# A change to a kernel

A Trainium2 kernel in raw Bass. Each change is traced through the code before it is run; then its result is given, and at the end why.

## The inputs

From the reference program:

~~~python
D_MODEL = 2048
BATCH = 1
SEQ = 256
DEPTH = 1
PLE_DIM = 256
MIX_WIDTH = D_MODEL
LRU_WIDTH = MIX_WIDTH // 2
LRU_BLOCKS = 16
LRU_BLOCK_DIM = LRU_WIDTH // LRU_BLOCKS
CONV_WIDTH = 4
LRU_C = 8.0
HEAD_DIM = 64
N_HEADS = (MIX_WIDTH - LRU_WIDTH) // HEAD_DIM
N_KV = 4
HEADS_PER_KV = N_HEADS // N_KV
KV_W = N_KV * HEAD_DIM
CMP_LEN = 32
CMP_STRIDE = 16
CMP_HIDDEN = 256
SEL_BLOCK = 64
N_SELECT = 16
N_LOCAL_FORCED = 2
WINDOW = 512
Q_BLOCK = 128
SEL_Q_CHUNK = 32
N_BUCKETS = 32
MAX_DISTANCE = 128
D_FF = 4 * D_MODEL
NORM_EPS = 1e-6
NEG_INF = -1e30
FORCE_SCORE = 1e4
IN_SIZES = (LRU_WIDTH, LRU_WIDTH, N_HEADS * HEAD_DIM, KV_W, KV_W, KV_W, KV_W, KV_W, KV_W, 3 * N_HEADS)
IN_DIM = sum(IN_SIZES)
SPLIT_POINTS = tuple(int(v) for v in np.cumsum(IN_SIZES)[:-1])
D_MIX = D_MODEL
MLSTM_WIDTH = D_MIX // 2
MLSTM_HEADS = 4
MLSTM_HEAD_DIM = MLSTM_WIDTH // MLSTM_HEADS
MLSTM_CHUNK = 128
S5_WIDTH = D_MIX - MLSTM_WIDTH
S5_GROUP = 16
S5_GROUPS = S5_WIDTH // S5_GROUP
def setup_inputs(seed=0):
    out = dict(first_inputs(seed))
    for name, value in second_inputs(seed + 1).items():
        if name != "x":
            out[name + "_2"] = value
    return out
def setup_inputs(seed=0):
    import zlib
    import numpy as np
    out = dict(_drawn_inputs(seed))
    spreads = {}
    factors = {'lru_ba': 8.0,
     'lru_bx': 7.535,
     'cmp_pe_k': 4.124,
     's5_lambda_re_2': 64.0,
     's5_lambda_im_2': 29.616,
     's5_log_dt_2': 35.8,
     's5_b_re_2': 39.456,
     's5_b_im_2': 40.736,
     's5_c_re_2': 39.72,
     's5_c_im_2': 37.76}
    for name, (base, spread) in spreads.items():
        noise = np.random.default_rng([zlib.crc32(name.encode()), seed]).standard_normal(out[name].shape)
        drawn = base * np.exp(spread * noise) if base else spread * noise
        out[name] = __import__('jax').numpy.asarray(drawn.astype(out[name].dtype))
    for name, factor in factors.items():
        out[name] = (out[name] * factor).astype(out[name].dtype)
    return out
~~~

## The kernel

This version passes the check below. Parts that the changes do not touch are left out, as marked.

~~~python
from collections import namedtuple
from contextlib import ExitStack
import math
import numpy as np
import concourse.bass as bass
from concourse import mybir
F32 = mybir.dt.float32
F32R = mybir.dt.float32r
BF16 = mybir.dt.bfloat16
U32 = mybir.dt.uint32
ALU = mybir.AluOpType
ACT = mybir.ActivationFunctionType
AX = mybir.AxisListType
P = 128
SEQ = 256
TT = SEQ // P
# ... lines 17 to 21 left out
NH = 16
NKV = 4
REP = NH // NKV
CMP_LEN, CMP_STRIDE = 32, 16
NCMP = (SEQ - CMP_LEN) // CMP_STRIDE + 1
# ... lines 27 to 37 left out
HALF = UNIT // 2
# ... lines 39 to 63 left out
        self.steps, self.raised, self.now = steps, {}, None
    def up(self, signal=None):
        s = self.steps if signal is None else signal
        self.raised[s.name] = self.raised.get(s.name, 0) + 1
        self.now = s, self.raised[s.name]
        return s, 1
def build(nc, A, out):
    with ExitStack() as ctx:
# ... lines 72 to 87 left out
        work = sb("work", P, 1536)
# ... lines 89 to 91 left out
        psum = ctx.enter_context(nc.psum_tensor("psum", [P, 8, 512], F32))
# ... lines 93 to 118 left out
        def flat(v):
            return v.rearrange("p a b -> p (a b)")
# ... lines 121 to 124 left out
        unit_done = sem("unit_done")
# ... lines 126 to 133 left out
        params_in, small_in, rel_stored, bias_in, later_in, params2_in = (
            sem(n) for n in "params_in small_in rel_stored bias_in later_in params2_in".split())
# ... lines 136 to 139 left out
        small_copied, small_turned, windows_made, gates_made, hid_made, compress_mm, compressed = (
            sem(n) for n in "small_copied small_turned windows_made gates_made hid_made compress_mm compressed".split())
        cmp_scored, cmp_biased, cmp_shifted, cmp_exp, scored0, scored1, biased0, biased1, neg_max, exp_done, weights_made = (
            sem(n) for n in "cmp_scored cmp_biased cmp_shifted cmp_exp scored0 scored1 biased0 biased1 neg_max exp_done weights_made".split())
        p0_scaled, p1_scaled, turned0, turned1, turn_out_act, turn_out_dve, pv_mm, attn_y = (
            sem(n) for n in "p0_scaled p1_scaled turned0 turned1 turn_out_act turn_out_dve pv_mm attn_y".split())
# ... lines 146 to 177 left out
        def group(parts, by, ring=THREE):
# ... lines 179 to 189 left out
            g = Group(parts=parts, banks=banks, before=[past.of for past in before], of=(by, evictions[by]),
# ... lines 191 to 200 left out
        def evicted(g):
            return evicted_by(g.of)
# ... lines 203 to 222 left out
        g_q = pairs_of(A["w_in"], 16, 8, "dve")
        n_gates = plan(A["w_gates"], KT * 3 * NH)
        n_cmp = [[[plan(A["cmp_w1"][w, f][:, c * HALF:(c + 1) * HALF], split=False) for c in range(2)] for f in range(2)]
# ... lines 226 to 256 left out
        def raw_free(n):
            return lo_ready[n] if units[n][2] else (unit_done, n + 1)
# ... lines 259 to 261 left out
        half_taken = [evicted(g) for g in groups if g.half is not None]
# ... lines 263 to 274 left out
        def end_of(g):
            return unit_done, g.units[-1] + 1
# ... lines 277 to 282 left out
        k_sel, k_win = cut(mix1, 6144, NKV, SEQ), cut(mix1, 7168, NKV, SEQ)
        k_cmp, v_cmp = (cut(mix1, 8192 + 1024 * i, NKV, SEQ)[0:HEAD] for i in range(2))
        bias = cut(mix1, 10240, NH, SEQ)
        bias_cmp = cut(mix1, 14336, TT, NCMP, NH)
# ... lines 287 to 293 left out
        hot_cmp = cut(mix1, temp, TT * NCMP, P)[0:NBUCKET + 1]
# ... lines 295 to 302 left out
        vc = work[0:NCMP, 448:704].rearrange("p (g d) -> p g d", g=NKV)
        blocks = [cut(mix1, temp + 1024 * w, KT, NKV * NCMP) for w in range(2)]
        hids = [cut(mix1, temp + 2048 + 128 * w, 2, NKV * NCMP) for w in range(2)]
        gate_of = gates.rearrange("p t (h b) -> p t h b", b=3)
        cmp_ps = psum[:, 7, SEQ:SEQ + 120].rearrange("p (t h n) -> p t h n", t=TT, h=REP)
        s0 = psum[:, 2:4, 0:SEQ].rearrange("p b (a s) -> p a b s", a=2)
        s1 = psum[:, 4:6, :].rearrange("p b (a s) -> p a b s", a=2)
        def buffers(g):
            def base(a, n):
                return mix1[:, attn + 3072 * (g % 2) + a:attn + 3072 * (g % 2) + a + n]
            p0 = [base(1536 * w, 512).rearrange("p (h s) -> p h s", h=REP) for w in range(2)]
            p1 = [base(1536 * w + 512, 1024).rearrange("p (h s) -> p h s", h=REP) for w in range(2)]
            pc = work[:, 704 + 120 * (g % 2):824 + 120 * (g % 2)].rearrange("p (t h n) -> p t h n", t=TT, h=REP)
            st = work[:, 944 + 64 * (g % 2):1008 + 64 * (g % 2)]
            return p0, p1, pc, st
        def half_of(v, i):
            return v[HEAD * (i % 2):HEAD * (i % 2) + HEAD]
        def head(v, g, i):
            return half_of(v, i)[:, (REP * g + i) // 2, :]
        def turned_of(hd):
            return cut(mix1, attn + 6144 + 1024 * (hd % 2), 1024)
        def by_bank(v):
            return v.rearrange("p (a b) s -> p a b s", b=2)
# ... lines 326 to 349 left out
        (dt, sx, sth, sn_, ang, tn, em1, mag, hs, sn1, cm1, cs1, arm1, ai, den, fr, fi, phi, t0) = (
# ... lines 351 to 414 left out
        def tensor_program(t):
            summed = [0]
            def mm(o, l, r, start, stop):
                return t.matmul(o, l, r, start=start, stop=stop)
# ... lines 419 to 434 left out
            def gemm_wide(g, x, x_at=None, besides=(), squares=False):
                for past in g.before:
                    t.wait_ge(*evicted_by(past))
                for j, part_ in enumerate(g.parts):
                    o = psum[:, g.banks[j], :]
                    k_first, k_end = part_[0][1], part_[-1][1] + 8
                    for n, k0 in part_:
# ... lines 442 to 445 left out
                        for k in range(k0, k0 + 8):
# ... lines 447 to 450 left out
                            if k == k0 + 7:
                                made.then_inc(unit_done, 1)
# ... lines 453 to 459 left out
            def gemm(g, x, x_at=None, between=None):
                for j, part_ in enumerate(g.parts):
                    o = psum[:, g.banks[0], j * SEQ:(j + 1) * SEQ]
                    k_first, k_last = part_[0][1], part_[-1][1] + 7
                    for at, (n, k0) in enumerate(part_):
                        if between is not None:
                            next(between, None)
                        if n == g.units[0]:
                            for past in g.before:
                                t.wait_ge(*evicted_by(past))
# ... lines 470 to 484 left out
                        made.then_inc(unit_done, 1)
            def gemm_tokens(pair_, x, between=None):
                for g in pair_:
                    for past in g.before:
                        t.wait_ge(*evicted_by(past))
                for n, k0 in pair_[0].parts[0]:
# ... lines 491 to 498 left out
                    for tile, g in enumerate(pair_):
                        o = psum[:, g.banks[0], 0:SEQ]
                        tok = slice(tile * P, (tile + 1) * P)
# ... lines 502 to 508 left out
                    made.then_inc(unit_done, 1)
            def gemm_small(n, width, bank, count):
# ... lines 511 to 517 left out
                made.then_inc(unit_done, 1)
# ... lines 519 to 531 left out
            for i in range(TT * NCMP):
# ... lines 533 to 538 left out
                    f = 4 * hf + i
                    b = 3 + f % 2
                    t.wait_ge(lru_conv, f + 1)
                    if f == 0:
                        t.wait_ge(small_in, 16 * 7)
                    if f >= 2:
                        t.wait_ge(lru_sig, f - 1)
                    else:
                        t.wait_ge(bias_copied, 2)
                    mm(psum[:, b, 0:SEQ], lru_w[:, 0, f, :], xc[:, i, :], True, True)
                    mm(psum[:, b, SEQ:], lru_w[:, 1, f, :], xc[:, i, :], True, True).then_inc(lru_mm, 1)
                    yield
                for _ in range(LRU_STEPS - 6):
                    yield
            def both(make):
                for hf in range(2):
                    yield from make(hf)
            beside = both(lru)
            t.wait_ge(*evicted(g_u[0]))
            for tile in range(TT):
                made = tr(psum[:, 7, SEQ + tile * P:SEQ + (tile + 1) * P], rstd[:, tile * P:(tile + 1) * P])
            made.then_inc(small_turned, 1)
            for i, g in enumerate(g_gate_in):
                gemm(g, x2, between=beside if i >= 2 else None)
            for g in g_kv:
                gemm(g, x2, between=beside)
            gemm_tokens(g_v_sel, x2, beside)
            gemm_tokens(g_v_win, x2, beside)
            for _ in beside:
                pass
            def lru_sums():
                yield
                yield
                t.wait_ge(mean_made, 1)
                for i in range(4):
                    yield
                    sums(1, i == 0, i == 3)
            beside = lru_sums()
            for g in g_q:
                gemm(g, x2, between=beside)
# ... lines 579 to 588 stand in the diff
                        t.wait_ge(slot_in[n % SLOTS], 16 * (n // SLOTS + 1))
                        wk = raw[:, n % SLOTS, :].rearrange("p (k f) -> p k f", k=8)
                        for i in range(8):
                            k = 8 * c + i
                            made = mm(psum[:, b, f * 60:(f + 1) * 60], wk[:, i, :], blk[:, k, :], k == 0, k == KT - 1)
                        made.then_inc(unit_done, 1)
            t.wait_ge(hid_made, 1)
            for f in range(2):
                made = mm(psum[0:HEAD, 6, 128:188], w2_cmp[:, 0, f, :], hids[0][:, f, :], f == 0, f == 1)
            made.then_inc(compress_mm, 1)
# ... lines 599 to 605 stand in the diff
            def score_compressed(g):
                for odd in range(2):
                    if odd == 0:
# ... lines 609 to 616 stand in the diff
                        t.wait_ge(cmp_scored, 2 * g + 1)
                    for tile in range(TT):
                        for i in (odd, odd + 2):
# ... lines 620 to 637 stand in the diff
                if i == 0:
                    t.wait_ge(p0_scaled, 2 * g + 2)
                    t.wait_ge(p1_scaled, 2 * g + 2)
                for w in range(2):
                    b = 6 if w == 0 else 1
                    if hd:
                        t.wait_ge(turn_out_act if w == 0 else turn_out_dve, hd)
                    tr(psum[:, b, 0:P], p0[w][:, i, :])
                    tr(psum[:, b, P:2 * P], p1[w][:, i, 0:P])
                    tr(psum[:, b, 2 * P:3 * P], p1[w][:, i, P:SEQ])
                    tr(psum[0:NCMP, b, 3 * P:4 * P], pc[:, w, i, :]).then_inc(turned0 if w == 0 else turned1, 1)
            def weigh_values(g, i):
                hd = REP * g + i
                turned = turned_of(hd)
                t.wait_ge(turn_out_act, hd + 1)
                t.wait_ge(turn_out_dve, hd + 1)
                t.wait_ge(cmp_biased, min(g + 2, NKV))
                if hd:
                    t.wait_ge(attn_y, hd)
                o = psum[0:HEAD, 7, 0:SEQ]
                late = psum[0:HEAD, 7, P:SEQ]
                d = slice(g * HEAD, (g + 1) * HEAD)
                for w, values in enumerate((v_sel, v_win)):
                    mm(o, values[:, 0, d], turned[:, 384 * w:384 * w + 256], w == 0, False)
                    mm(late, values[:, 1, d], turned[:, 384 * w + 256:384 * w + 384], False, False)
                mm(o, vc[:, g, :], turned[0:NCMP, 768:1024], False, True).then_inc(pv_mm, 1)
# ... lines 664 to 672 stand in the diff
                yield
                for g in range(NKV):
                    for i in range(REP):
                        if g + 1 < NKV and i == 0:
                            score_compressed(g + 1)
                        if g + 1 < NKV and i < 2:
                            score(g + 1, i)
                        if i + 1 < REP:
                            turn_head(g, i + 1)
                        elif g + 1 < NKV:
                            turn_head(g + 1, 0)
                        weigh_values(g, i)
                        yield
            beside = attention()
            for i, g in enumerate(g_out0):
                gemm(g, x2, AT_LRU if i == 0 else None, beside)
            for _ in beside:
                pass
            for i, g in enumerate(g_out1):
                gemm(g, x2, AT_NSA if i == 0 else None)
                if i == 0:
                    t.wait_ge(attn_y, NH)
                    sums(4)
            t.wait_ge(mean_made, 3)
            sums_of_added(1)
            t.wait_ge(mean_made, 4)
            for c in range(MLP_CHUNKS):
                for i, g in enumerate(g_w1[c]):
                    gemm_wide(g, x2, AT_MLP if c == 0 and i == 0 else None, squares=c == 0 and i == 0)
                for i, g in enumerate(g_w2[c]):
                    gemm_wide(g, mlp_hid, AT_HID + 16 * c if i == 0 else None)
            t.wait_ge(later_in, 16)
            for c, n in enumerate(n_proj):
                if c == 1:
                    t.wait_ge(mean_made, 5)
                    sums_of_added(2)
                t.wait_ge(slot_in[n % SLOTS], 16 * (n // SLOTS + 1))
                w = raw[:, n % SLOTS, :].rearrange("p (f k j) -> p f k j", f=4, k=2)
                for f in range(0, 4, 2):
                    g = g_emb[2 * c + f // 2]
                    for past in g.before:
                        t.wait_ge(*evicted_by(past))
# ... lines 715 to 717 left out
                made.then_inc(unit_done, 1)
# ... lines 719 to 722 left out
            def s5_out(p):
# ... lines 724 to 727 left out
                for j in range(2):
# ... lines 729 to 731 left out
                    s = slice(j * SEQ, (j + 1) * SEQ)
# ... lines 733 to 735 left out
            def s5():
                def inputs(p):
# ... lines 738 to 741 left out
                    if p % 4 == 0:
                        t.wait_ge(*evicted(g_u2[p // 4]))
# ... lines 744 to 783 left out
            def mlstm():
# ... lines 785 to 807 left out
                for tile in range(TT):
                    tok = slice(tile * P, (tile + 1) * P)
# ... lines 810 to 827 left out
                for hd in range(MH):
                    vs = slice(hd * MD, (hd + 1) * MD)
# ... lines 830 to 874 left out
            def score_queries(i):
                yield
                yield
                t.wait_ge(*evicted(g_wq[i]))
# ... lines 879 to 886 left out
            def beside_units():
# ... lines 888 to 890 left out
                t.wait_ge(*evicted(g_wq[-1]))
# ... lines 892 to 924 left out
        def vector_program(v):
# ... lines 926 to 928 left out
            def ahead(n):
                while split_to[0] <= min(n + SPLITS - 1, len(units) - 1):
                    m = split_to[0]
                    split_to[0] += 1
                    if units[m][2]:
                        hi, lo = halves_of(m)
                        v.wait_ge(hi_made, turn[m] + 1)
                        v.tensor_tensor(lo, raw[:, m % SLOTS, 0:units[m][1]], hi.bitcast(F32),
                                        ALU.subtract).then_inc(*up(lo_made))
            def pass_units(g, *besides):
                for n in g.units:
                    ahead(n)
# ... lines 941 to 1005 left out
            def softplus_neg(dst, x, neg, e, z, z2, turn_):
# ... lines 1007 to 1009 left out
                v.wait_ge(minus_abs_exp, turn_)
# ... lines 1011 to 1028 left out
            def small_copy(n, width, bank, factors=None):
                ahead(n)
                v.wait_ge(unit_done, n + 1)
# ... lines 1032 to 1039 left out
            for i in range(0, KT, 2):
                low_gained(h[:, i:i + 2, :], x2, i, "norm_mix_pre", i)
                if i == 0:
                    ahead(1 - SPLITS)
                if i == 6:
                    ahead(2 - SPLITS)
# ... lines 1046 to 1054 left out
            v.tensor_copy(bias_cmp.rearrange("p a b c -> p (a b c)"),
                          psum[:, 4, 0:TT * NCMP * NH]).then_inc(*up(bias_copied))
# ... lines 1057 to 1060 left out
            def lru(hf):
# ... lines 1062 to 1085 left out
                for i in range(4):
                    s = slice(i * SEQ, (i + 1) * SEQ)
# ... lines 1088 to 1100 left out
                v.wait_ge(*end_of(g))
                times_rstd(gate_in[:, 2 * i:2 * i + 2, :], two(whole(g))).then_inc(*up(gemm_dve))
                if i == 0:
                    v.wait_ge(small_turned, 1)
                    v.tensor_copy(rstd_tok, psum[:, 7, SEQ:SEQ + 2 * P:P]).then_inc(*up())
            for i, g in enumerate(g_kv):
                pass_units(g, beside)
                v.wait_ge(*end_of(g))
                if i >= 2:
                    v.wait_ge(*evicted(g_kv[i - 2]))
                times_rstd(two(xs[:, i % 2, :]), two(whole(g))).then_inc(*up(xs_made))
            pass_units(g_v_sel[0], beside)
            pass_units(g_v_win[0], beside)
            for _ in beside:
                pass
            def windows():
                v.wait_ge(small_in, 16 * 7)
                for w, src in enumerate((k_cmp, v_cmp)):
                    v.wait_ge(*evicted(g_kv[w]))
                    v.wait_ge(*mine.now)
                    for m in range(2):
                        for par in range(2):
                            for g in range(NKV):
                                s = src[:, g, :].rearrange("p (a kk two) -> p kk two a", kk=8, two=2)
                                s = s[:, :, par, m:m + NCMP]
                                o = blocks[w][64 * par:64 * par + 64, 8 * m:8 * m + 8, g * NCMP:(g + 1) * NCMP]
                                e = pe_cmp[:, w, :].rearrange("p (m kk two) -> p m kk two", m=2, two=2)[:, m, :, par]
                                made = v.tensor_tensor(o, s, e.unsqueeze(2).broadcast_to([HEAD, 8, NCMP]), ALU.add)
                            made.then_inc(*up(windows_made))
                            yield
                root(4, MW, rstd_lru)
                yield
            beside = windows()
            for i, g in enumerate(g_q):
                pass_units(g, beside)
                v.wait_ge(*end_of(g))
                v.scalar_tensor_tensor(out=q[:, 2 * i:2 * i + 2, :], in0=two(whole(g)), scalar=HEAD ** -0.5,
                                       in1=per_token(rstd[:, :]), op0=ALU.mult, op1=ALU.mult).then_inc(*up(gemm_dve))
            for _ in beside:
                pass
# ... lines 1141 to 1152 stand in the diff
                        ahead(n)
            def shift_compressed(g):
                p0, p1, pc, st = buffers(g)
                hs = slice(REP * g, REP * g + REP)
                top = st[:, 0:8].rearrange("p (t h) -> p t h", t=TT)
                v.wait_ge(cmp_scored, 2 * g + 2)
                if g >= 2:
                    v.wait_ge(turned0, REP * (g - 1))
                    v.wait_ge(turned1, REP * (g - 1))
                else:
                    v.wait_ge(gates_made, 1)
                for tile in range(TT):
                    made = v.tensor_tensor(pc[:, tile], cmp_ps[:, tile], bias_cmp[:, tile, :, hs].rearrange("p n h -> p h n"),
                                           ALU.add)
                made.then_inc(*up(cmp_biased))
                v.wait_ge(*mine.now)
                v.tensor_reduce(top, pc, AX.X, ALU.max).then_inc(*up())
                v.wait_ge(*mine.now)
                for tile in range(TT):
                    made = v.tensor_tensor(pc[:, tile], pc[:, tile],
                                           top[:, tile].unsqueeze(2).broadcast_to([P, REP, NCMP]), ALU.subtract)
                made.then_inc(*up(cmp_shifted))
            def weigh_compressed(g):
                p0, p1, pc, st = buffers(g)
                hs = slice(REP * g, REP * g + REP)
                tot_ = st[:, 8:16].rearrange("p (t h) -> p t h", t=TT)
                v.wait_ge(cmp_exp, g + 1)
                v.tensor_reduce(tot_, pc, AX.X, ALU.add).then_inc(*up())
                v.wait_ge(*mine.now)
                v.reciprocal(tot_, tot_).then_inc(*up())
                v.wait_ge(*mine.now)
                for tile in range(TT):
                    made = v.tensor_scalar(tot_[:, tile], tot_[:, tile], con("any")[:, tile:tile + 1], None, ALU.mult)
                made.then_inc(*up())
                v.wait_ge(*mine.now)
                v.tensor_tensor(tot_, tot_, gate_of[:, :, hs, 0], ALU.mult).then_inc(*up())
                v.wait_ge(*mine.now)
                for tile in range(TT):
# ... lines 1191 to 1214 stand in the diff
                sm_ = st[:, 24 + 16 * w:32 + 16 * w]
                sm3 = sm_.rearrange("p (t h) -> p t h", t=TT)
                v.wait_ge(exp_done, 2 * g + w + 1)
                v.reciprocal(sm_, sm_).then_inc(*up())
                v.wait_ge(*mine.now)
                v.tensor_tensor(sm3, sm3, gate_of[:, :, hs, 1 + w], ALU.mult).then_inc(*up(weights_made))
                v.wait_ge(*mine.now)
                v.tensor_tensor(p0[w], p0[w], sm_[:, 0:4].unsqueeze(2).broadcast_to([P, REP, P]),
                                ALU.mult).then_inc(*up(p0_scaled))
            def turn_head(g, i):
                hd = REP * g + i
                turned = turned_of(hd)
                v.wait_ge(turned1, hd + 1)
                if hd >= 2:
                    v.wait_ge(pv_mm, hd - 1)
                v.tensor_copy(turned[:, 384:768], psum[:, 1, 0:384])
                v.tensor_copy(turned[0:NCMP, 768 + P:768 + 2 * P], psum[0:NCMP, 1, 384:512]).then_inc(*up(turn_out_dve))
            def split_heads(g):
# ... lines 1233 to 1246 stand in the diff
                yield
                for g in range(NKV):
                    for i in range(REP):
                        more = g + 1 < NKV
                        if more and i == 0:
                            shift_compressed(g + 1)
                        if more and i < 2:
                            add_bias(g + 1, i)
                        if i + 1 < REP:
                            turn_head(g, i + 1)
                        elif more:
                            turn_head(g + 1, 0)
                        if more and i < 2:
                            take_max(g + 1, i)
                        if more and i == 1:
                            weigh_compressed(g + 1)
                        if more and 1 <= i < 3:
                            weigh(g + 1, i - 1)
                        if g and i == 1:
                            split_heads(g - 1)
                        yield
                split_heads(NKV - 1)
            beside = attention()
            for g in g_out0:
                pass_units(g, beside)
            for _ in beside:
                pass
            for i, g in enumerate(g_out1):
                o, x = flat(projected_pair(2 * i)), xs[:, i % 2, :]
                pass_units(g)
                if i == 0:
                    root(4, MW)
                v.wait_ge(*end_of(g))
                times_rstd(two(x), two(whole(g))).then_inc(*up())
                v.wait_ge(*evicted(g_out0[i]))
                v.wait_ge(*mine.now)
                v.tensor_tensor(o, o, x, ALU.add).then_inc(*up(gemm_dve))
            root(1, D)
            def split_pair(i):
                low_gained(h[:, i:i + 2, :], x2, i, "norm_mlp_pre", i)
            for i in add_normed(projected_pair):
# ... lines 1288 to 1304 left out
            def s5_tables():
                yield
                p1 = 6.28125
                p2 = float(np.float32(np.round((TWO_PI - p1) * 2 ** 24) / 2 ** 24))
                p3 = TWO_PI - p1 - p2
# ... lines 1310 to 1316 left out
                for k, (part_p, base) in enumerate(((p1, sth), (p2, ang), (p3, ang))):
# ... lines 1318 to 1335 left out
                v.scalar_tensor_tensor(out=cm1, in0=hs, scalar=-2.0, in1=hs, op0=ALU.mult, op1=ALU.mult).then_inc(*up())
# ... lines 1337 to 1390 left out
            for n in n_proj:
                ahead(n)
            for i, g in enumerate(g_sig):
                e2, hh = flat(emb[:, 2 * i:2 * i + 2, :]), flat(h[:, 2 * i:2 * i + 2, :])
                pass_units(g)
                v.wait_ge(*evicted(g))
# ... lines 1397 to 1406 left out
            def s5():
                yield
                for p in range(PAIRS + 2):
# ... lines 1410 to 1413 left out
                    def scan(j):
                        v.wait_ge(*mine.now)
                        s = slice(j * SEQ, (j + 1) * SEQ)
# ... lines 1417 to 1484 left out
            def mlstm():
# ... lines 1486 to 1498 left out
                for tile in range(TT):
                    ps = psum[:, 3 + tile, :].rearrange("p (h s) -> p h s", h=MH)
                    v.wait_ge(spread_mm, tile + 1)
                    if tile == 0:
                        v.tensor_reduce(c_max[:, 0:4], ps, AX.X, ALU.max)
# ... lines 1504 to 1510 left out
                v.tensor_reduce(within_max, diag, AX.X, ALU.max).then_inc(*up())
# ... lines 1512 to 1530 left out
                for tile in range(TT):
                    cols4 = slice(MH * tile, MH * tile + MH)
# ... lines 1533 to 1565 left out
                for i in range(8):
                    tile, hd = i // MH, i % MH
                    tok = slice(tile * P, (tile + 1) * P)
# ... lines 1569 to 1600 left out
            def top16(vals, idx, src):
                a, b = slice(0, 8), slice(8, 16)
# ... lines 1603 to 1617 left out
            def routing():
# ... lines 1619 to 1641 left out
                for s in range(2):
                    for tile in range(TT):
                        for hh in range(2):
# ... lines 1645 to 1660 left out
                            v.tensor_reduce(lists[:, s, tile, hh * n:(hh + 1) * n], o, AX.X, ALU.add).then_inc(*up())
# ... lines 1662 to 1668 left out
                v.tensor_reduce(peak, bf, AX.X, ALU.add).then_inc(*up())
# ... lines 1670 to 1676 left out
            def make_hots(batch):
                at, toks = batch % 2, slice(HOTS * batch, HOTS * batch + HOTS)
# ... lines 1679 to 1769 left out
        def scalar_program(a):
# ... lines 1771 to 1774 left out
            def ahead(n):
                while split_to[0] <= min(n + SPLITS - 1, len(units) - 1):
                    m = split_to[0]
                    split_to[0] += 1
                    if units[m][2]:
                        a.wait_ge(slot_in[m % SLOTS], 16 * (m // SLOTS + 1))
                        if turn[m] >= SPLITS:
                            a.wait_ge(unit_done, split_units[turn[m] - SPLITS] + 1)
                        a.activation(halves_of(m)[0], raw[:, m % SLOTS, 0:units[m][1]], ACT.Copy).then_inc(*up(hi_made))
            def pass_units(g, *besides):
                for n in g.units:
                    ahead(n)
# ... lines 1787 to 1841 left out
            for i in range(0, KT, 2):
# ... lines 1843 to 1845 left out
                if i == 0:
                    ahead(1 - SPLITS)
                if i == 6:
                    ahead(2 - SPLITS)
# ... lines 1850 to 1862 left out
            a.activation(spl[2], spl[2], ACT.Exp).then_inc(*up(minus_abs_exp))
            def lru(hf):
                yield
                yield
                for i in range(4):
# ... lines 1868 to 1870 left out
                    a.activation(rg[:, i, :], psum[:, b, 0:SEQ], ACT.Sigmoid, bias=col("lru_ba", f))
                    a.activation(ig[:, i, :], psum[:, b, SEQ:], ACT.Sigmoid, bias=col("lru_bx", f)).then_inc(*up(lru_sig))
# ... lines 1873 to 1876 left out
                for i in range(4):
                    s = slice(4 * hf + i, 4 * hf + i + 1)
                    a.activation(th[:, i, :], rg[:, i, :], ACT.Tanh, scale=spl[0][:, s])
                yield
                for i in range(4):
                    s = slice(4 * hf + i, 4 * hf + i + 1)
                    made = a.activation(dec[:, i, :], rg[:, i, :], ACT.Exp, scale=spl[1][:, s])
# ... lines 1884 to 1893 left out
                a.wait_ge(*evicted(g_gate_in[2 * hf + 1]))
                a.activation(gt, gt, ACT.Gelu_apprx_tanh).then_inc(*up(lru_gelu))
# ... lines 1896 to 1901 left out
                src = two(src)
                d = dst.rearrange("p (a two) t -> p a two t", two=2)
                scaled[0] += 1
                a.wait_ge(xs_made, scaled[0])
                for low in range(2 if dst.shape[0] == P else 1):
                    for half in range(2):
                        made = a.activation(d[HEAD * low:HEAD * low + HEAD, :, half, :],
                                            src[HEAD * half:HEAD * half + HEAD], ACT.Copy)
                made.then_inc(*up(gemm_act))
            def to_tokens(dst, pair_, between):
                pass_units(pair_[0], between)
                a.wait_ge(*end_of(pair_[0]))
                for tile, g in enumerate(pair_):
                    a.activation(dst[:, tile, :], whole(g)[:, 0:SEQ], ACT.Copy,
                                 scale=rstd_tok[:, tile:tile + 1]).then_inc(*up(gemm_act))
            beside = both(lru)
            for i, g in enumerate(g_gate_in):
                pass_units(g, *([beside] if i >= 2 else []))
            for i, (g, dst) in enumerate(zip(g_kv, (k_cmp, v_cmp, k_sel, k_win))):
                pass_units(g, beside)
                to_groups(dst, xs[:, i % 2, :])
            to_tokens(v_sel, g_v_sel, beside)
            to_tokens(v_win, g_v_win, beside)
            for _ in beside:
                pass
            def lru_squares():
                a.wait_ge(lru_y, 2)
                for i in range(0, 8, 2):
                    yield
                    square(flat(y[:, i:i + 2, :]))
                for _ in range(4):
                    yield
                root(rstd_lru)
                yield
            beside = lru_squares()
            for g in g_q:
                pass_units(g, beside)
            for _ in beside:
                pass
            ahead(n_gates)
# ... lines 1942 to 1958 stand in the diff
                a.wait_ge(neg_max, 2 * g + w + 1)
                for tile, pr in enumerate((p0[w], p1[w])):
                    for i in range(REP):
                        j = REP * tile + i
# ... lines 1963 to 1968 stand in the diff
                a.wait_ge(turned0, hd + 1)
                if hd >= 2:
                    a.wait_ge(pv_mm, hd - 1)
                a.activation(turned[:, 0:384], psum[:, 6, 0:384], ACT.Copy)
                a.activation(turned[0:NCMP, 768:768 + P], psum[0:NCMP, 6, 384:512], ACT.Copy).then_inc(*up(turn_out_act))
            def weigh_values(g, i):
                hd = REP * g + i
                at = HEAD * (hd % 2)
                a.wait_ge(pv_mm, hd + 1)
# ... lines 1978 to 1986 stand in the diff
                yield
                for g in range(NKV):
                    for i in range(REP):
                        more = g + 1 < NKV
                        if i + 1 < REP:
                            turn_head(g, i + 1)
                        elif more:
                            turn_head(g + 1, 0)
                        weigh_values(g, i)
                        if i + 1 == REP:
                            a.wait_ge(*mine.now)
                            high_gained(y[:, 8 + 2 * g:10 + 2 * g, :], x2, 8 + 2 * g, "gnorm_nsa", 2 * g)
                        if more and i == 0:
                            exp_compressed(g + 1)
                        if more and i < 2:
                            exponentials(g + 1, i)
                        yield
            beside = attention()
            rest = iter(())
            for i, g in enumerate(g_out0):
                pass_units(g, rest, beside)
                rest = evict_beside(g, flat(projected_pair(2 * i)))
            for _ in rest:
                pass
            for _ in beside:
                pass
            a.wait_ge(*mine.now)
            for i in range(8, KT, 2):
                square(flat(y[:, i:i + 2, :]))
            for i, g in enumerate(g_out1):
                pass_units(g)
                if i == 0:
                    root()
                o = projected_pair(2 * i)
                a.wait_ge(*evicted(g))
                square(flat(o), 1)
                gained(o, o, "norm_mix_post", 2 * i)
            root()
            for i in range(0, KT, 2):
                a.wait_ge(h_added, i // 2 + 1)
# ... lines 2027 to 2035 left out
            def result_pair(o, g, norm=None, gain=None, i=0):
                take_half(g)
                yield
                if norm is not None:
                    a.wait_ge(*evicted(g))
# ... lines 2041 to 2044 left out
            def s5_tables():
                a.activation(dt, col("s5_dt", 0, ST), ACT.Exp).then_inc(*up(s5_powers))
# ... lines 2047 to 2051 left out
                a.activation(hs, ang, ACT.Sin, scale=0.5)
# ... lines 2053 to 2055 left out
                for p in range(PAIRS):
# ... lines 2057 to 2075 left out
                    a.activation(cs, cs, ACT.Identity, scale=-2.0, bias=1.0).then_inc(*up(s5_trig))
# ... lines 2077 to 2093 left out
            def project(c):
                if c < 4:
                    ahead(n_proj[c])
                    a.wait_ge(unit_done, n_proj[c] + 1)
# ... lines 2098 to 2170 left out
            ahead(n_gates2)
# ... lines 2172 to 2183 left out
            def mlstm():
                a.wait_ge(minus_abs, 2)
                a.activation(exp_f, exp_f, ACT.Exp).then_inc(*up(minus_abs_exp))
# ... lines 2187 to 2192 left out
                a.activation(wl, wl, ACT.Exp)
                a.activation(inter, inter, ACT.Exp)
                a.activation(floor, neg_m, ACT.Exp)
                for i in range(8):
                    made = a.activation(diag[:, i, :], diag[:, i, :], ACT.Exp, bias=neg_m[:, i:i + 1])
# ... lines 2198 to 2236 left out
            for i, g in enumerate(g_out2_0):
                pass_units(g)
                a.wait_ge(*evicted(g))
# ... lines 2240 to 2246 left out
            def beside_units():
# ... lines 2248 to 2250 left out
                a.activation(tail(256, 256), tail(256, 256), ACT.Exp).then_inc(*up(logits_exp))
# ... lines 2252 to 2269 left out
                for c in range(V_CHUNKS):
                    for j in range(8):
                        yield
                        if j == 0:
                            a.wait_ge(unit_done, (g_peer_v[c - 2] if c >= 2 else g_peer_u)[-1].units[-1] + 1 if c else 1)
# ... lines 2275 to 2288 left out
            def expert_pair(i, g):
# ... lines 2290 to 2292 left out
                a.wait_ge(*evicted(g))
# ... lines 2294 to 2313 left out
        def gpsimd_program(e):
# ... lines 2315 to 2337 left out
            for g in range(NKV):
                p0, p1, pc, st = buffers(g)
                for w in range(2):
                    sm_ = st[:, 24 + 16 * w:32 + 16 * w]
                    e.wait_ge(weights_made, 2 * g + w + 1)
                    e.tensor_tensor(p1[w], p1[w], sm_[:, 4:8].unsqueeze(2).broadcast_to([P, REP, SEQ]),
# ... lines 2344 to 2346 left out
            e.wait_ge(unit_done, g_w2[-1][-1].units[-1] + 1)
# ... lines 2348 to 2391 left out
        def sync_program(s):
# ... lines 2393 to 2432 left out
            for n, (src, width, _) in enumerate(units):
# ... lines 2434 to 2448 left out
                if 0 <= b < 16:
                    s.wait_ge(rel_stored, 16)
                    rows = bass.AP(tensor=scratch.tensor, offset=P - 1 - b, ap=[[384 - 16, 8], [8 * 384, NH], [1, SEQ]])
                    s.dma_start(bias[b::16], rows).then_inc(bias_in, 16)
# ... lines 2453 to 2497 left out
def kernel(**inputs):
# ... lines 2499 to 2517 left out
    t, n = np.arange(P), np.arange(NCMP)
    dist = (np.arange(TT)[:, None, None] * P + t[None, None, :]) - (n[None, :, None] * CMP_STRIDE + CMP_LEN - 1)
    arrays["hot_rel"] = _one_hot(SEQ - 1 - i)
    arrays["hot_cmp"] = _one_hot(dist).reshape(NBUCKET + 1, TT * NCMP, P)
# ... lines 2522 to 2557 left out
~~~

## The check

Each version is built for the chip and then run in the instruction-level simulator with its race detector on. The run must end, and the outputs must be finite and agree with the reference within bounds. A version can fail by a data race, a semaphore race, a deadlock, NaN or inf, wrong values, a read of memory that it has not written, or a refusal by the build. The simulator fills memory that was never written with NaN and refuses most reads of bytes that still belong to an earlier tile. The race detector takes semaphore waits and drains, with what follows from them, as order. Queue order serves between TensorE's matmuls and transposes, except in the row-tile case below; on another engine it does not order a compute instruction's write after an earlier compute instruction's read, whatever the distance. It also counts as data races, when nothing orders them, two engines on one PSUM bank and 32-partition quadrant, reads included; two matmuls from different row tiles of one tiling mode into one bank and quadrant; and two Pool instructions in which different Q7 cores both read or both write the same 16 partitions, the cores being counted from each operand's start partition. A wait on an engine's compute instruction covers its earlier compute instructions. Most reads of SBUF or PSUM bytes last written under another tensor's name are refused, padding included.

## Change 1, to the kernel above

~~~diff
--- before.py
+++ after.py
@@ -579,10 +579,25 @@
             for _ in beside:
                 pass
             gemm_small(n_gates, 3 * NH, 5, 1)
+            def score(g, w):
+                keys_, turn_ = (k_sel, k_win)[w], 2 * g + w
+                if turn_:
+                    t.wait_ge(biased0, turn_)
+                for i in range(REP):
+                    made = mm(s0[:, i // 2, i % 2, :], head(q, g, i)[:, 0:P], half_of(keys_, i)[:, g, 0:P], True, True)
+                made.then_inc(scored0, 1)
+                if turn_:
+                    t.wait_ge(biased1, turn_)
+                for i in range(REP):
+                    made = mm(s1[:, i // 2, i % 2, :], head(q, g, i)[:, P:SEQ], half_of(keys_, i)[:, g, :], True, True)
+                made.then_inc(scored1, 1)
             t.wait_ge(windows_made, 4 * 2)
             t.wait_ge(gates_made, 1)
+            for past in g_q:
+                t.wait_ge(*evicted(past))
             for w, blk in enumerate(blocks):
-                b = 6 - w
+                score(0, w)
+                b = (6, 1)[w]
                 for f in range(2):
                     for c in range(2):
                         n = n_cmp[w][f][c]
@@ -599,7 +614,7 @@
             t.wait_ge(hid_made, 2)
             for g in range(NKV):
                 for f in range(2):
-                    made = mm(psum[0:NCMP, 5, 128 + 64 * g:192 + 64 * g], hids[1][:, f, g * NCMP:(g + 1) * NCMP],
+                    made = mm(psum[0:NCMP, 1, 128 + 64 * g:192 + 64 * g], hids[1][:, f, g * NCMP:(g + 1) * NCMP],
                               w2_cmp[:, 1, f, :], f == 0, f == 1)
             made.then_inc(compress_mm, 1)
             heads_out = [0]
@@ -609,8 +624,6 @@
                         if g == 0:
                             t.wait_ge(compressed, 2)
                             t.wait_ge(mean_made, 2)
-                            for past in g_q:
-                                t.wait_ge(*evicted(past))
                         if heads_out[0]:
                             t.wait_ge(attn_y, heads_out[0])
                     else:
@@ -620,18 +633,6 @@
                             made = mm(cmp_ps[:, tile, i, :], head(q, g, i)[:, tile * P:(tile + 1) * P],
                                       half_of(kc, i)[:, g * NCMP:(g + 1) * NCMP], True, True)
                     made.then_inc(cmp_scored, 1)
-            def score(g, w):
-                keys_, turn_ = (k_sel, k_win)[w], 2 * g + w
-                if turn_:
-                    t.wait_ge(biased0, turn_)
-                for i in range(REP):
-                    made = mm(s0[:, i // 2, i % 2, :], head(q, g, i)[:, 0:P], half_of(keys_, i)[:, g, 0:P], True, True)
-                made.then_inc(scored0, 1)
-                if turn_:
-                    t.wait_ge(biased1, turn_)
-                for i in range(REP):
-                    made = mm(s1[:, i // 2, i % 2, :], head(q, g, i)[:, P:SEQ], half_of(keys_, i)[:, g, :], True, True)
-                made.then_inc(scored1, 1)
             def turn_head(g, i):
                 p0, p1, pc, st = buffers(g)
                 hd = REP * g + i
@@ -664,9 +665,6 @@
                 heads_out[0] = hd + 1
             def attention():
                 score_compressed(0)
-                score(0, 0)
-                yield
-                score(0, 1)
                 yield
                 yield
                 turn_head(0, 0)
@@ -1141,12 +1139,33 @@
             small_copy(n_gates, 3 * NH, 5, rstd)
             v.wait_ge(*evicted(g_kv[3]))
             scaled_split(y[:, 0:8, :], x2, "gnorm_lru", 8, rstd_lru)
+            def add_bias(g, w):
+                p0, p1, pc, st = buffers(g)
+                hs = slice(REP * g, REP * g + REP)
+                turn_ = 2 * g + w
+                if turn_ == 0:
+                    v.wait_ge(bias_in, 16 * 16)
+                v.wait_ge(scored0, turn_ + 1)
+                v.tensor_tensor(by_bank(p0[w]), s0, by_bank(bias[:, hs, P:SEQ]), ALU.add).then_inc(*up(biased0))
+                v.wait_ge(scored1, turn_ + 1)
+                v.tensor_tensor(by_bank(p1[w]), s1, by_bank(bias[:, hs, :]), ALU.add).then_inc(*up(biased1))
+            def take_max(g, w):
+                p0, p1, pc, st = buffers(g)
+                mx = st[:, 16 + 16 * w:24 + 16 * w]
+                v.wait_ge(*mine.now)
+                v.tensor_reduce(mx[:, 0:4], p0[w], AX.X, ALU.max)
+                v.tensor_reduce(mx[:, 4:8], p1[w], AX.X, ALU.max).then_inc(*up())
+                v.wait_ge(*mine.now)
+                v.tensor_scalar(mx, mx, -1.0, None, ALU.mult).then_inc(*up(neg_max))
+            for w in range(2):
+                add_bias(0, w)
+                take_max(0, w)
             v.wait_ge(compress_mm, 1)
             for low in range(2):
                 made = v.tensor_copy(kc[HEAD * low:HEAD * low + HEAD], psum[0:HEAD, 6, 128:188])
             made.then_inc(*up(compressed))
             v.wait_ge(compress_mm, 2)
-            v.tensor_copy(vc.rearrange("p g d -> p (g d)"), psum[0:NCMP, 5, 128:384]).then_inc(*up(compressed))
+            v.tensor_copy(vc.rearrange("p g d -> p (g d)"), psum[0:NCMP, 1, 128:384]).then_inc(*up(compressed))
             for row in n_cmp:
                 for pair_ in row:
                     for n in pair_:
@@ -1191,24 +1210,6 @@
                     made = v.tensor_tensor(pc[:, tile], pc[:, tile],
                                            tot_[:, tile].unsqueeze(2).broadcast_to([P, REP, NCMP]), ALU.mult)
                 made.then_inc(*up())
-            def add_bias(g, w):
-                p0, p1, pc, st = buffers(g)
-                hs = slice(REP * g, REP * g + REP)
-                turn_ = 2 * g + w
-                if turn_ == 0:
-                    v.wait_ge(bias_in, 16 * 16)
-                v.wait_ge(scored0, turn_ + 1)
-                v.tensor_tensor(by_bank(p0[w]), s0, by_bank(bias[:, hs, P:SEQ]), ALU.add).then_inc(*up(biased0))
-                v.wait_ge(scored1, turn_ + 1)
-                v.tensor_tensor(by_bank(p1[w]), s1, by_bank(bias[:, hs, :]), ALU.add).then_inc(*up(biased1))
-            def take_max(g, w):
-                p0, p1, pc, st = buffers(g)
-                mx = st[:, 16 + 16 * w:24 + 16 * w]
-                v.wait_ge(*mine.now)
-                v.tensor_reduce(mx[:, 0:4], p0[w], AX.X, ALU.max)
-                v.tensor_reduce(mx[:, 4:8], p1[w], AX.X, ALU.max).then_inc(*up())
-                v.wait_ge(*mine.now)
-                v.tensor_scalar(mx, mx, -1.0, None, ALU.mult).then_inc(*up(neg_max))
             def weigh(g, w):
                 p0, p1, pc, st = buffers(g)
                 hs = slice(REP * g, REP * g + REP)
@@ -1233,14 +1234,9 @@
                 low_gained(y[:, 8 + 2 * g:10 + 2 * g, :], x2, 8 + 2 * g, "gnorm_nsa", 2 * g)
             def attention():
                 shift_compressed(0)
-                add_bias(0, 0)
-                take_max(0, 0)
-                yield
-                add_bias(0, 1)
-                take_max(0, 1)
+                weigh(0, 0)
+                yield
                 weigh_compressed(0)
-                weigh(0, 0)
-                yield
                 weigh(0, 1)
                 yield
                 turn_head(0, 0)
@@ -1942,17 +1938,6 @@
             a.wait_ge(small_turned, 2)
             a.activation(flat(gates), psum[:, 5, SEQ:SEQ + 96], ACT.Sigmoid).then_inc(*up(gates_made))
             high_parts(x2, 8)
-            for w in range(2):
-                for pair_ in n_cmp[w]:
-                    for n in pair_:
-                        ahead(n)
-                a.wait_ge(unit_done, n_cmp[w][1][1] + 1)
-                a.activation(flat(hids[w]), psum[:, 6 - w, 0:120], ACT.Gelu_apprx_tanh).then_inc(*up(hid_made))
-            def exp_compressed(g):
-                p0, p1, pc, st = buffers(g)
-                pcf = pc.rearrange("p t h n -> p (t h n)")
-                a.wait_ge(cmp_shifted, g + 1)
-                a.activation(pcf, pcf, ACT.Exp).then_inc(*up(cmp_exp))
             def exponentials(g, w):
                 p0, p1, pc, st = buffers(g)
                 mx, sm_ = st[:, 16 + 16 * w:24 + 16 * w], st[:, 24 + 16 * w:32 + 16 * w]
@@ -1963,6 +1948,18 @@
                         made = a.activation(pr[:, i, :], pr[:, i, :], ACT.Exp, bias=mx[:, j:j + 1],
                                             accum_out=sm_[:, j:j + 1])
                 made.then_inc(*up(exp_done))
+            for w in range(2):
+                for pair_ in n_cmp[w]:
+                    for n in pair_:
+                        ahead(n)
+                exponentials(0, w)
+                a.wait_ge(unit_done, n_cmp[w][1][1] + 1)
+                a.activation(flat(hids[w]), psum[:, (6, 1)[w], 0:120], ACT.Gelu_apprx_tanh).then_inc(*up(hid_made))
+            def exp_compressed(g):
+                p0, p1, pc, st = buffers(g)
+                pcf = pc.rearrange("p t h n -> p (t h n)")
+                a.wait_ge(cmp_shifted, g + 1)
+                a.activation(pcf, pcf, ACT.Exp).then_inc(*up(cmp_exp))
             def turn_head(g, i):
                 hd = REP * g + i
                 turned = turned_of(hd)
@@ -1978,9 +1975,6 @@
                 a.activation(y[at:at + HEAD, 8 + hd // 2, :], psum[0:HEAD, 7, 0:SEQ], ACT.Copy).then_inc(*up(attn_y))
             def attention():
                 exp_compressed(0)
-                exponentials(0, 0)
-                yield
-                exponentials(0, 1)
                 yield
                 yield
                 turn_head(0, 0)
~~~

### Trace

1. The hunks in order.
- PE: `score` moves above the compress loop. `for past in g_q: t.wait_ge(*evicted(past))` moves ahead of it. `score(0, w)` runs in front of each half of the compress products, and `b` goes from (6, 5) to (6, 1).
- PE: the second-layer value product goes to bank 1, columns 128:384.
- PE: `score_compressed` loses the g_q waits.
- PE: the old `score` is removed, and `attention()` drops `score(0, 0)`, `score(0, 1)` and one yield.
- DVE: `add_bias` and `take_max` move up. Both run for g=0 before `compress_mm`. The `vc` copy reads bank 1.
- DVE: `attention()` becomes shift, `weigh(0, 0)`, yield, `weigh_compressed(0)`, `weigh(0, 1)`, yield.
- ACT: `exponentials` moves up and `exponentials(0, w)` precedes each Gelu. The Gelu reads bank (6, 1)[w]. `attention()` drops the two exponentials and one yield.

2. Definitions. `score` uses `s0`, `s1`, `head`, `half_of`, all made in `build`. `add_bias`, `take_max` and `exponentials` use `buffers` and `by_bank`, also made in `build`, and each is defined above its first call. No name is used too early.

3. Do the operands of `score(0, 0)` exist? `q` is written by the DVE with `.then_inc(*up(gemm_dve))`, and the g_q waits now stand before the loop. `k_sel` and `k_win` are written by ACT in `to_groups`, which precedes the ACT sigmoid that raises `gates_made`. PE has `t.wait_ge(gates_made, 1)` first, and a wait on an engine's compute instruction covers its earlier compute instructions. Closed.

4. Banks 2 to 5 at `score(0, 0)`. `s0` is banks 2 and 3, `s1` banks 4 and 5. The lru products used banks 3 and 4. ACT read them in its lru part, before `gates_made`. Bank 5 held the gates product, read by the DVE `small_copy`, then the turned gates at SEQ:SEQ+96, read by the sigmoid raising `gates_made`. The small copy feeds that sigmoid through `small_turned`. Earlier g_q banks are freed by the evicted waits. Closed.

5. Would the old bank 5 have been hit? The compress product for w=1 and its value product used bank 5, which `s1` now fills. Both have moved to bank 1, as have the two readers: `psum[:, (6, 1)[w], 0:120]` on ACT and `psum[0:NCMP, 1, 128:384]` on DVE. All four places agree.

6. Bank 1 by hand. The w=1 products fill columns 0:60 (f=0, k=0..15) and then 60:120 (f=1). Each group ends before the next begins, so clearing the bank's bits at a start hurts nothing (the Trainium skill, PSUM page). ACT reads after `unit_done` of the last w=1 unit. PE writes 128:384 only after `t.wait_ge(hid_made, 2)`. DVE reads after `compress_mm` 2. The next PE write to bank 1 is `turn_head(0, 0)`, after `score_compressed(0)` with `compressed` 2. Columns 128+64*3+64 = 384 fit in the bank's 512.

7. Bank 6. The w=0 product is read by ACT before `hid_made` 1, and PE writes 128:188 after that wait. DVE reads after `compress_mm` 1. No other writer comes before `compressed` 2. Meanwhile ACT may read bank 1 while PE writes bank 6: different banks.

8. Row tiles. Head i uses partitions 64*(i%2) onward and bank i%2 of `s0` or `s1`. Heads 0 and 2 go to bank 2, heads 1 and 3 to bank 3. Within `score`, two row tiles never meet in one bank.

9. Score counters. PE: turn 0 has no wait and raises `scored0` and `scored1` to 1. Turn 1 waits `biased0` 1 and `biased1` 1. DVE: `add_bias(0, 0)` waits for 1 and 1, raises both biased to 1; `add_bias(0, 1)` waits for 2. A middle turn, g=1 w=0, has number 2, waits `biased0` 2 and gets it. The last turn, g=3 w=1, is 7. Every increment stays in order.

10. Does PE, DVE and ACT close a cycle? PE does score 0, w=0 products, score 1 (needs DVE biased 1), w=1 products, then `hid_made` 1. DVE `take_max` waits only on itself; `add_bias(0, 0)` needs `scored0` 1. ACT does `exponentials(0, 0)` after `neg_max` 1, then Gelu 0. Then come the w=1 `ahead` calls, whose slot loads may need w=1 units done. PE reaches those units without any ACT increment beyond `high_parts(x2, 8)`. `exponentials(0, 1)` needs `neg_max` 2, whose chain through PE turn 1 and DVE needs no ACT increment beyond `high_parts(x2, 8)`. No cycle among the three.

11. Does the sync queue close one? `v.wait_ge(bias_in, 16 * 16)` now stands before PE can pass `score(0, 1)`. The 16 loads `s.dma_start(bias[b::16], rows)` are issued inside the unit loop, one per `b`, between waits for freed slots. PE stops after n_cmp[0], four units before the old point. Load 15 must be issued within SLOTS units of that. The definition of `b` and SLOTS is left out, so this cannot be settled. The loads being early in the unit order would close it.

12. `p0` and `p1` for g=0. They lie at mix1 columns attn .. attn+3071. `blocks` are at temp .. temp+2047 and `hids` at temp+2048 .. temp+2303. Previously the first write of `p0` followed all compress products. Now DVE writes `p0[0]` while PE reads `blocks[0]`, with `scored0` raised before those reads. If attn and temp overlap in the g=0 part, that is a race and a corruption. The values of attn and temp are in left-out lines. Nothing printed shows them overlapping.

13. Earlier tenants of attn other than `blocks`. ACT's lru work precedes `gates_made`, and PE's precedes the score. DVE's window reads precede `windows_made`, on which PE waited. The `add_bias` wait for `scored0` inherits all of it. The `scaled_split` just in front reads `y` and writes `x2`; its body is left out. The write of `p0` is ordered for everything printed.

14. `st` in work. For g=0 it is 944:1008. `take_max` writes 960:968 and 976:984 (w=0 is 16:24, w=1 is 32:40), the accumulators 968:976 and 984:992. The old guard `v.wait_ge(gates_made, 1)` in `shift_compressed` now comes later, but PE waited on `gates_made` before `scored0`, so DVE inherits it. `vc` at 448:704 and `pc` at 704:824 are disjoint.

15. `take_max` waits `mine.now` after `biased1`, covering both adds. ACT's exponentials wait `neg_max` 2*g+w+1, giving 1 and 2. `exp_done` is then 1 and 2. `weigh(0, 0)` waits 1. It ends on a DVE write of `p0[0]`. `weigh_compressed(0)` waits `cmp_exp` 1 and works on `pc` and `st` 8:16, which `weigh` does not touch. `weights_made` stays at 1 then 2 for GpSimd.

16. `cmp_ps` is bank 7. PE writes it after `mean_made` 2, a wait kept in place. Banks 2 to 5 and bank 1 do not depend on that wait as far as printed: the roots on ACT and DVE precede the gates chain, which PE waited for.

17. Yields. All three `attention()` generators lose one yield each, PE now having two after `score_compressed(0)` plus the turn. They differ only in how work lies between units. `turn_head(0, 0)` on PE needs `p0_scaled` 2 and `p1_scaled` 2. DVE reaches `weigh(0, 1)` after `cmp_exp` 1, which ACT gives from `exp_compressed(0)`, its first act. DVE `pass_units` may want `hi_made` from ACT; ACT passes the same units at the same places, without waiting for DVE's later weights. Closed.

18. Weighing. Every printed access is ordered. The riskiest new access is DVE's write of `p0[0]` beside the compress products. For printed tenants it is closed by `v.wait_ge(scored0, turn_ + 1)` behind PE's `gates_made` and `windows_made` waits. The open points are the placement of attn against temp (a data race if they overlap) and the place of the bias loads in the unit order (a deadlock if late). The forecast is a pass, with a data race the likeliest alternative.

Verdict before the run: it passes the check (chance of passing: 64 in 100).

### Result

The version passed the check. It also gave the right result on a Trainium2 chip.

## Why change 1 passed

A near version failed with a data race:

~~~text
RaceCondition: Single-core race (core 0)
READ(work) without proper synchronization with prior op WRITE(work) which is Activation instruction #192, but this READ is only synchronized with Activation instructions through #191.
Prior Instruction I-3265 : ACT Activation wait:S[cmp_shifted]>=1 out=[dt.float32@work_set+704:[[1536, 128], [1, 120]]] in=[dt.float32@work_set+704:[[1536, 128], [1, 120]], 0, 1, 0] func=ActivationFunctionType.Exp  update:S[cmp_exp]++1
[cut]
~~~

From that version to this one:

~~~diff
--- before.py
+++ after.py
@@ -1236,7 +1236,7 @@
                 shift_compressed(0)
                 weigh(0, 0)
+                yield
+                weigh_compressed(0)
                 weigh(0, 1)
-                yield
-                weigh_compressed(0)
                 yield
                 turn_head(0, 0)
~~~

The easiest break is the new order of DVE work in `attention()`. `turn_head(0, 0)` on PE transposes `pc[:, w, i, :]`, but of the waits printed in it only `t.wait_ge(p0_scaled, 2 * g + 2)` and `t.wait_ge(p1_scaled, 2 * g + 2)` can vouch for DVE work on `pc`, the second through GpSimd's wait on `weights_made`, which `weigh` raises before `p0_scaled`. They protect `pc` only if `weigh_compressed(0)` comes before the `p0_scaled` increment of `weigh(0, 1)`. The passing version keeps that order. `weigh_compressed(0)` waits for `cmp_exp`, so `p0_scaled` 2 covers both the ACT exponential and the DVE multiplies into `pc`.

The near version called `weigh_compressed(0)` after `weigh(0, 1)`. `p0_scaled` 2 could then arrive with `pc` unfinished. The message names the write as the ACT Exp at `work_set+704`, 120 wide, which is `pc` for g=0. It says the read is synchronized only through ACT #191, one short of #192. It does not name the reader, which is likely the PE transpose of `pc`. The rule that a wait on an engine's compute instruction covers its earlier compute instructions comes from the stated check. The pairing of `p0_scaled` with `pc` comes from the code.

The other new overlap holds too. `s1` fills bank 5, and all four compress accesses moved to bank 1.

The trace in hindsight. The forecast was right. Steps 5 to 10 carried the bank and counter checks. Steps 15 and 17 set down the DVE order and the `p0_scaled` 2 wait, but never asked what orders PE's read of `pc`, so the place where the near version broke was not tested.

Step 11 is false in "four units before the old point". The old `score(0, 1)` came after all 8 compress units and one `g_out0` unit, 9 against 4, so five. Step 12 is false in "temp+2048 .. temp+2303". The two `hids` views of 2 * 60 elements end at temp+2295, and the `blocks` views of 16 * 60 at temp+1983, not temp+2047.

Steps 4, 11, 12 and 16 rested partly on left-out lines. The pass settles the doubts on bias loading and on attn against temp.

To carry over. When work is reordered before a shared counter such as `p0_scaled`, list every buffer the waiter then reads, and check that each one's last writer stands before that increment or before another one that the waiter waits for.
